# A change to a kernel

A Trainium2 kernel in raw Bass. Each change is traced through the code before it is run; then its result is given, and at the end why.

## The inputs

From the reference program:

~~~python
D_MODEL = 1024
BATCH = 1
SEQ = 128
DEPTH = 1
DEC_BATCH = 1
DEC_SEQ = 512
PAST_LEN = 128
GRID_W = 64
EPS = 1e-6
HY_CH = 512
HY_SHORT = 3
HY_EMB = 33
HY_FILT_HID = 64
HY_MIN_DECAY = math.log(1e-2) / 1.5
HY_MAX_DECAY = math.log(1e-2) / 0.3
GLA_HEADS = 4
GLA_DK = 64
GLA_DV = 128
GLA_KEY = GLA_HEADS * GLA_DK
GLA_VAL = GLA_HEADS * GLA_DV
GLA_RANK = 16
GLA_GATE_NORM = 16.0
GLA_CHUNK = 64
MIX_W = HY_CH + GLA_VAL
IN_COLS = 3 * HY_CH + 2 * GLA_KEY + 2 * GLA_VAL + 2 * GLA_RANK
PEER_HEADS = 8
PEER_NKEYS = 128
PEER_EXPERTS = PEER_NKEYS * PEER_NKEYS
PEER_DQ = 256
PEER_TOPK = 16
PEER_BLOCK = 128
kernel_name = "hyena_gla_peer_diffusion_step"
~~~

The reference program's inputs, by name, type and shape:

~~~text
x_prompt: float32 [1, 128, 1024]
x_sample: float32 [1, 512, 1024]
state_gla: float32 [1, 1, 2, 4, 64, 128]
c: float32 [1, 1024]
c_ctx: float32 [1024]
w_ada: float32 [1, 1024, 6144]
b_ada: float32 [1, 6144]
norm_pre1: float32 [1, 1024]
norm_post1: float32 [1, 1024]
norm_pre2: float32 [1, 1024]
norm_post2: float32 [1, 1024]
w_in: float32 [1, 1024, 3104]
hy_conv_w: float32 [1, 3, 1536]
hy_conv_b: float32 [1, 1536]
hf_w1: float32 [1, 33, 64]
hf_b1: float32 [1, 64]
hf_w2: float32 [1, 64, 64]
hf_b2: float32 [1, 64]
hf_w3: float32 [1, 64, 1024]
hf_freq: float32 [1, 64]
hy_bias: float32 [1, 512]
gla_w2_f: float32 [1, 16, 256]
gla_b_f: float32 [1, 256]
gla_w2_b: float32 [1, 16, 256]
gla_b_b: float32 [1, 256]
gla_norm: float32 [1, 128]
w_out: float32 [1, 1024, 1024]
peer_wq: float32 [1, 1024, 2048]
peer_keys: float32 [1, 8, 2, 128, 128]
peer_u: float32 [1, 16384, 1024]
peer_v: float32 [1, 16384, 1024]
~~~

## The kernel

This version passes the check below. Parts that the changes do not touch are left out, as marked.

~~~python
import math
from contextlib import ExitStack
import numpy as np
import concourse.bass as bass
from concourse import mybir
ALU = mybir.AluOpType
ACT = mybir.ActivationFunctionType
AX_X = mybir.AxisListType.X
F32 = mybir.dt.float32
F32R = mybir.dt.float32r
U32 = mybir.dt.uint32
U16 = mybir.dt.uint16
BF16 = mybir.dt.bfloat16
P = 128
D = 1024
KD = D // P
LP, LS = 128, 512
T = LP + LS
TH = T // 2
NT = T // P
# ... lines 21 to 32 left out
PH, NKEYS, TOPK = 8, 128, 16
HP = 2 * PH
HK = PH * TOPK
NBLK = 128
# ... lines 37 to 47 left out
C_ALL = C_GB + 4
NADA = 12
# ... lines 50 to 56 stand in the diff
BLK_C = BLK_A + NTD * NB_B
RING = 8
R2 = 4
# ... lines 60 to 68 stand in the diff
MIX_ORDER = [("mix", 0), ("mix", 1), ("mix", 2), ("turn", 0), ("mix", 3), ("turn", 1), ("mix", 4), ("turn", 2),
             ("turn", 3), ("ada", 10), ("turn", 4), ("ada", 11)]
# ... lines 71 to 73 left out
def seq_of(tile):
    return 0 if tile == 0 else 1
# ... lines 76 to 82 stand in the diff
    with ctx:
        base = 16 * KiB + 256
        def at(name, kib, shape, dt=F32):
            return nc.alloc_sbuf_tensor_at(name, shape, dt, offset=int(base + kib * KiB))
        def sem(name):
            return ctx.enter_context(nc.semaphore(name))
# ... lines 89 to 125 left out
        mix_sb = at("mix_sb", 148, [P, NT, D])
        diag = at("diag", 168, [P, 2, 512])
        sq_scr = at("sq_scr", 172, [P, D])
        h2T = at("h2T", 128, [P, KD, T])
        scores = at("scores", 148, [P, NT, HP, NKEYS])
        keysT = at("keysT", 188, [P, HP, NKEYS])
# ... lines 132 to 138 stand in the diff
        cols_hk = at("cols_hk", 28, [P, 3, TD])
# ... lines 140 to 160 stand in the diff
        vlo = at("vlo", 187, [P, R2, D], F32R)
        vgat = at("vgat", 40, [P, GSLOT, D])
        y0 = at("y0", 56, [P, D])
        x1b = at("x1b", 60, [P, NT, D])
        yout = at("yout", 80, [P, NT, D])
# ... lines 166 to 171 left out
        ident = small("ident", [P, 128])
# ... lines 173 to 200 left out
        selw = at("selw", 188, [P, NT, 3, HK])
        work = at("work", 140, [P, 10, HK])
        itopf = at("itopf", 145, [P, HP, 16])
        ps = ctx.enter_context(nc.psum_tensor("ps", [P, 8, 512], F32))
        order = ["fa_p", "fa_s", "ada0", "fb_p", "fb_s", "ada1", "adc0", "ada2"]
# ... lines 206 to 220 left out
        order += [f"kv{c}{d}" for c, d in KV_ORDER]
        for c in range(NT):
            order += [f"at{c}0", f"at{c}1"] + {0: ["ada8"], 1: ["ada9"], 2: ["adc8"], 3: ["adc9"]}.get(c, [])
            order += [f"o{c - 1}"] if c else []
        order += [f"o{NT - 1}"]
        order += [f"gr0{s}{h}" for s in range(2) for h in range(2)]
# ... lines 227 to 233 stand in the diff
                order += [f"gr1{s}{h_}" for s in range(2) for h_ in range(2)]
            else:
                order += [f"sc{h-1}p", f"sc{h-1}s"]
        order += [f"sc{HP-1}p", f"sc{HP-1}s"]
        unit = {u: n for n, u in enumerate(order)}
# ... lines 239 to 246 left out
        def wait_unit(eng, u):
            eng.wait_ge(bank_full, unit[u] + 1)
        def drain_of(u):
            return drained[unit[u] % 8]
        def wait_drained(eng, u):
            eng.wait_ge(drained[unit[u] % 8], unit[u] // 8 + 1)
# ... lines 253 to 307 left out
        h2lo_ready = sem("h2lo_ready")
# ... lines 309 to 319 left out
        def last_unit(l):
            kind, i = l
# ... lines 322 to 335 left out
        x1_stored = sem("x1_stored")
        ld_x1 = sem("ld_x1")
        idx_ready = sem("idx_ready")
        u_gathered = [sem(f"u_gathered{b}") for b in range(GSLOT)]
        v_gathered = [sem(f"v_gathered{b}") for b in range(GSLOT)]
        dot_done = sem("dot_done")
        dots_gelu = sem("dots_gelu")
        w0_ready = sem("w0_ready")
        y0_zero = sem("y0_zero")
        v_added = sem("v_added")
# ... lines 346 to 353 left out
        gelu_done = sem("gelu_done")
        topk_exp_in = sem("topk_exp_in")
        topk_exp = sem("topk_exp")
# ... lines 357 to 369 stand in the diff
        w_ready = sem("w_ready")
        whi_ready = sem("whi_ready")
        wlo_ready = sem("wlo_ready")
        y_ssq = sem("y_ssq")
        y_ms = sem("y_ms")
        y_rt = sem("y_rt")
# ... lines 376 to 383 stand in the diff
                body(it, False, *more)
        def y_bank(t):
# ... lines 386 to 388 left out
        def _(sp_):
# ... lines 390 to 399 left out
            def load_w(l):
                kind, i = l
# ... lines 402 to 441 left out
            sp_.dma_start(x_dram.rearrange("(t p) d -> p t d", p=P), x_sb[:]).then_inc(x1_stored, 16)
            load_w(loads[-1])
            def load_u(n, slot):
                sp_.dma_start(uraw[:, slot], u_t[bass.ds(n, 1)].rearrange("o p k e -> p (o k) e")
# ... lines 446 to 452 stand in the diff
                load_u(n, n)
            def step_a(it, first):
# ... lines 455 to 466 left out
            def step_b(it, first):
                for b in range(NB_B):
                    n = it * NB_B + b + BLK_A
                    store_a(n, b % 4)
                    sp_.wait_ge(uhi_ready, n + 1)
                    sp_.wait_ge(ulo_ready, n + 1)
                    load_u(n + 4, b % 4)
                    if b == 0 and not first:
                        store_g(it * 2 - 1, 1, 1)
                    elif b == HALF:
                        store_g(it * 2, 0, 1)
                    elif b % HALF == HALF - 1:
                        half = b // HALF
                        sp_.wait_ge(gate_staged, it * 32 + 16 * (half + 1))
                        store_g(it * 2 + half, half, 0)
            loop(sp_, NTD, step_b)
            store_g(NTD * 2 - 1, 1, 1)
            def load_2(n):
                b = n % R2
# ... lines 486 to 499 stand in the diff
                store_a(n, n % 4)
                if n + 4 < NBLK:
# ... lines 502 to 504 left out
                if n == BLK_C + 4:
                    for b in range(2):
                        sp_.wait_ge(g_stored[b], 32 * NTD)
                    for b in range(4):
                        sp_.wait_ge(a_stored[b], 16 * (BLK_C // 4))
# ... lines 510 to 512 left out
            for b in range(4):
                sp_.wait_ge(a_stored[b], 16 * (NBLK // 4))
# ... lines 515 to 519 left out
            sp_.wait_ge(h_full, NBLK)
# ... lines 521 to 526 left out
        def _(pe):
            def rows(t):
                return slice(t * P, (t + 1) * P)
            def transposes(u, pieces):
                wait_bank_free(pe, u)
                for j, a in enumerate(pieces):
                    last = pe.transpose(bank(u, j * P, (j + 1) * P), a, ident[:])
                last.then_inc(bank_full, 1)
            def both(up, us, m, pieces, wait=None):
                wait_bank_free(pe, up)
# ... lines 537 to 631 left out
            for c in range(CT):
                cc = slice(c * P, (c + 1) * P)
                up, us = f"yi{c}p", f"yi{c}s"
                wait_bank_free(pe, up)
                pe.matmul(bank(up, 0, LP), Yc[:, 0, cc], tabp[:, 2], start=True, stop=False)
                pe.matmul(bank(up, 0, LP), Yn[:, 0, cc], tabp[:, 3], start=False, stop=True).then_inc(bank_full, 1)
# ... lines 638 to 724 left out
            for kind, t in MIX_ORDER:
# ... lines 726 to 733 left out
                elif kind == "ada":
                    ada(t)
                else:
                    pe.wait_ge(xn2_ready, t + 1)
                    for h in range(2):
# ... lines 739 to 746 stand in the diff
                wait_drained(pe, f"q{h}s")
                wait_bank_free(pe, f"sc{h}p")
                pe.matmul(bank(f"sc{h}p", 0, NKEYS), qbuf[:, h % 2, 0:LP], keysT[:, h, :], start=True, stop=True
# ... lines 750 to 755 left out
            def three_parts(ua, ub, whi_, wlo_):
                wait_bank_free(pe, ua)
                wait_bank_free(pe, ub)
                for k in range(KD):
                    for j, (w, h) in enumerate(((whi_, h2hi), (whi_, h2lo), (wlo_, h2hi))):
                        st, en = k == 0 and j == 0, k == KD - 1 and j == 2
                        first = pe.matmul(bank(ua, 0, TH), w[:, k, :], h[:, k, 0:TH], start=st, stop=en)
                        last = pe.matmul(bank(ub, 0, TH), w[:, k, :], h[:, k, TH:T], start=st, stop=en)
                first.then_inc(bank_full, 1)
                last.then_inc(bank_full, 1)
            pe.wait_ge(h2lo_ready, NT)
# ... lines 767 to 775 left out
            for b in range(8):
                pe.wait_ge(drained[b], len([u for u in order if unit[u] % 8 == b]))
            def first_products(n, b, first, beside=None):
                pe.wait_ge(uhi_ready, n + 1)
                pe.wait_ge(ulo_ready, n + 1)
                if not (first and b < 4):
                    pe.wait_ge(gelu_done, n - 3)
# ... lines 783 to 789 stand in the diff
                    if beside:
                        beside(k)
            def step_a(it, first):
                for b in range(4):
                    first_products(it * 4 + b, b, first)
            def slots_to_rows(d):
                if d >= NTD:
                    return
                pe.wait_ge(sel_ready, d + 1)
                if d >= 2:
                    pe.wait_ge(cl_drained, d - 1)
                for j in range(3):
                    last = pe.transpose(ps[:, 6 + d % 2, j * P:(j + 1) * P], selw[:, 1 + d, j, :], ident[:])
                last.then_inc(cl_full, 1)
# ... lines 804 to 810 stand in the diff
                        tok = it * P + q
                        quad = q // 4
                        if q % 4 == 0 and not (first and quad < 4):
                            pe.wait_ge(gate_staged, it * 32 + quad - 3)
                        pe.wait_ge(onehot_ready, tok + 1)
                        if k == 0:
# ... lines 817 to 824 stand in the diff
                pe.wait_ge(vhi_ready, n + 1)
                pe.wait_ge(whi_ready, n + 1)
                pe.wait_ge(vlo_ready, n + 1)
                pe.wait_ge(wlo_ready, n + 1)
# ... lines 829 to 834 left out
            def step_2(it, first):
                for b in range(R2):
                    second_ready(it * R2 + b)
                    for t in range(1, NT):
                        if first and b == 0 and t == 1:
                            pe.wait_ge(gate_staged, TD // 4)
                        if first and b == 0 and t == 3:
                            pe.wait_ge(gelu_done, NBLK)
                        last = second_products(b, t, first and b == 0, False)
                    last.then_inc(s2_used, 1)
# ... lines 845 to 854 left out
        def _(dve):
            chain = [0]
            def seq(ins):
                chain[0] += 1
                ins.then_inc(seq_dve, 1)
                dve.wait_ge(seq_dve, chain[0])
            def rsqrt_mean(row, n, width, ms, rt, parts=1):
# ... lines 862 to 864 left out
                dve.tensor_scalar(v, v, 1.0 / width, EPS, ALU.mult, ALU.add).then_inc(ms, 1)
# ... lines 866 to 873 left out
            for layer, (name, b) in enumerate((("fa", 0), ("fb", 1))):
                for s in "ps":
# ... lines 876 to 878 left out
                    dve.tensor_scalar(ft[:, 0, c0:c1], bank(u, 0, c1 - c0)[0:HID], hfc[:, b:b + 1], hfc[:, 2:3],
                                      ALU.add, ALU.mult).then_inc(drain_of(u), 1)
# ... lines 881 to 887 left out
            def modulation(i):
# ... lines 889 to 891 left out
                dve.tensor_tensor(mod[:, 4 * i:4 * i + 4, :], seq_pair,
                                  colv[:, C_BADA + 4 * i:C_BADA + 4 * i + 4].unsqueeze(2).broadcast_to([P, 4, 2]),
                                  ALU.add).then_inc(drain_of(u), 1)
# ... lines 895 to 898 left out
            for t in range(NT):
# ... lines 900 to 907 left out
                dve.tensor_tensor(km[:, t], ytmp[:, 0], ytmp[:, 1], ALU.subtract).then_inc(kpm_ready, 1)
# ... lines 909 to 1100 left out
            def rsqrt_of(v, ms, rt, n):
                dve.tensor_scalar(v, v, 1.0 / D, EPS, ALU.mult, ALU.add).then_inc(ms, 1)
                dve.wait_ge(rt, n)
                seq(dve.reciprocal(v, v))
            def mixed(t):
# ... lines 1106 to 1110 left out
                dve.tensor_tensor(x_sb[:, t], x_sb[:, t], mix_sb[:, t], ALU.add).then_inc(x1_ready, 1)
# ... lines 1112 to 1140 left out
            pos = work[:, 1].bitcast(U32)
            def best_experts(t):
                val4 = sval[:, t].rearrange("p (h w) k -> p h w k", w=2)
                seq(dve.tensor_copy(itopf[:], sidx[:, t]))
                off = 0
                for a0, na, nb in CAND:
                    last = dve.tensor_tensor(cand[:, :, off:off + na * nb].rearrange("p h (a b) -> p h a b", b=nb),
                                             val4[:, :, 0, a0:a0 + na].unsqueeze(3).broadcast_to([P, PH, na, nb]),
                                             val4[:, :, 1, 0:nb].unsqueeze(2).broadcast_to([P, PH, na, nb]), ALU.add)
                    off += na * nb
                seq(last)
                for h in range(PH):
                    c_ = cand[:, h]
                    b0, b1 = best[:, 16 * h:16 * h + 8], best[:, 16 * h + 8:16 * h + 16]
                    seq(dve.max(b0, c_))
                    seq(dve.match_replace(crep[:], b0, c_, NEG))
                    dve.max_index(pos[:, 16 * h:16 * h + 8], b0, c_)
                    seq(dve.max(b1, crep[:]))
                    seq(dve.max_index(pos[:, 16 * h + 8:16 * h + 16], b1, crep[:]))
                bv = best.rearrange("p (h k) -> p h k", k=TOPK)
                seq(dve.tensor_tensor(selw[:, t, 2].rearrange("p (h k) -> p h k", k=TOPK), bv,
                                      bv[:, :, 0:1].broadcast_to([P, PH, TOPK]), ALU.subtract))
                sh = [work[:, 2 + j].bitcast(U32) for j in range(4)]
                ra, rb, tmp = work[:, 6], work[:, 7], work[:, 8]
                for j in range(4):
                    last = dve.tensor_scalar(sh[j], pos, 4 - j, None, ALU.logical_shift_right)
                seq(last)
                seq(dve.scalar_tensor_tensor(ra, sh[1], -2.0, sh[0], ALU.add, ALU.max))
                seq(dve.scalar_tensor_tensor(ra, sh[2], -8.0, ra, ALU.add, ALU.max))
                seq(dve.scalar_tensor_tensor(ra, sh[3], -24.0, ra, ALU.add, ALU.max))
                seq(dve.tensor_scalar(rb, ra, 8.0, 16.0, ALU.mult, ALU.add))
                seq(dve.scalar_tensor_tensor(rb, ra, 16.0, rb, ALU.mult, ALU.min))
                for m, c in ((4.0, 32.0), (2.0, 48.0)):
                    seq(dve.tensor_scalar(tmp, ra, m, c, ALU.mult, ALU.add))
                    seq(dve.tensor_tensor(rb, rb, tmp, ALU.min))
                seq(dve.tensor_tensor(rb, pos, rb, ALU.subtract))
                i4 = itopf[:].rearrange("p (h w) k -> p h w k", w=2)
                for j, rank in enumerate((ra, rb)):
                    seq(dve.tensor_tensor(oneh[:], rank.unsqueeze(2).broadcast_to([P, HK, 16]),
                                          iota[:, 0:16].unsqueeze(1).broadcast_to([P, HK, 16]), ALU.is_equal))
                    o4 = oneh[:].rearrange("p (h k) a -> p h k a", k=TOPK)
                    seq(dve.tensor_tensor(o4, o4, i4[:, :, j, :].unsqueeze(2).broadcast_to([P, PH, TOPK, 16]), ALU.mult))
                    seq(dve.tensor_reduce(selw[:, t, j], oneh[:], AX_X, ALU.add))
            dve.wait_ge(h2lo_ready, NT)
            dve.wait_ge(stored, 16)
            for h in range(HP):
                up, us = f"sc{h}p", f"sc{h}s"
                wait_unit(dve, up)
                dve.tensor_copy(scores[:, 0, h], bank(up, 0, NKEYS)).then_inc(drain_of(up), 1)
                wait_unit(dve, us)
                dve.tensor_copy(scores[:, 1:NT, h], bank(us).rearrange("p (t n) -> p t n", n=NKEYS)).then_inc(drain_of(us), 1)
                wait_drained(dve, up)
                wait_drained(dve, us)
# ... lines 1194 to 1206 stand in the diff
            for t in range(NT):
                ev = selw[:, t, 2].rearrange("p (h k) -> p h k", k=TOPK)
                seq(dve.tensor_reduce(work[:, 2, 0:PH], ev, AX_X, ALU.add))
# ... lines 1210 to 1216 stand in the diff
            for d in range(NTD):
                dd = slice(d * P, (d + 1) * P)
                dve.wait_ge(cl_full, d + 1)
                c3 = cols_hk[:, 0:3, dd]
                dve.tensor_copy(c3, ps[:, 6 + d % 2, 0:3 * P].rearrange("p (j n) -> p j n", j=3)).then_inc(cl_drained, 1)
                dve.wait_ge(cl_drained, d + 1)
            dve.wait_ge(x1_stored, 16)
            dve.wait_ge(ulo_ready, BLK_A + 1)
            def split_u(n, b):
                dve.wait_ge(uhi_ready, n + 1)
# ... lines 1227 to 1246 stand in the diff
                        dve.wait_ge(onehot_used, q + 1 - RING)
                    dve.tensor_scalar(eA[:, q % RING], iota[:], cols_hk[:, 0, q:q + 1], cols_hk[:, 2, q:q + 1],
# ... lines 1249 to 1294 stand in the diff
                rsqrt_of(v, y_ms, y_rt, n + 1)
                y_ = y0[:] if t == 0 else ps[:, y_bank(t):y_bank(t) + 2, :].rearrange("p a e -> p (a e)")
                seq(dve.scalar_tensor_tensor(yout[:, t], y_, v, g2row[:, seq_of(t)], ALU.mult, ALU.mult))
                dve.tensor_tensor(yout[:, t], yout[:, t], x1b[:, t], ALU.add).then_inc(y_fin, 1)
# ... lines 1299 to 1302 left out
        def _(act):
            chain = [0]
            def seq(ins):
                chain[0] += 1
                ins.then_inc(seq_act, 1)
                act.wait_ge(seq_act, chain[0])
            def move(u, dst, src=None, func=ACT.Copy, **kw):
                wait_unit(act, u)
                act.activation(dst, bank(u) if src is None else src, func, **kw).then_inc(drain_of(u), 1)
# ... lines 1312 to 1397 left out
            def mixed(t):
                for h in range(2):
# ... lines 1400 to 1402 left out
                    act.activation(mix_sb[:, t, h * 512:(h + 1) * 512], bank(u), ACT.Copy).then_inc(drain_of(u), 1)
# ... lines 1404 to 1411 left out
            def turned(t):
                for h in range(2):
                    wait_drained(act, f"tr2_{t}{h}")
                act.activation(h2hi[:, :, t * P:(t + 1) * P], h2T[:, :, t * P:(t + 1) * P], ACT.Copy).then_inc(h2hi_ready, 1)
            for kind, t in MIX_ORDER:
                if kind == "ada":
                    mod_row(t)
# ... lines 1419 to 1425 stand in the diff
                    wait_w(act, l)
                if h >= 2:
                    wait_unit(act, f"q{h - 2}s")
                act.activation(qwhi[:, h % 2], wtile(l)[:, :, (h % 4) * P:(h % 4 + 1) * P], ACT.Copy).then_inc(qwhi_ready, 1)
            act.wait_ge(h2lo_ready, NT)
            split_q(0)
            for h in range(HP):
# ... lines 1433 to 1436 left out
                for a, s in enumerate("ps"):
                    u = f"q{h}{s}"
# ... lines 1439 to 1444 stand in the diff
                    act.wait_ge(h_full, n - 1)
                    act.wait_ge(ulo_ready, n - 1)
                act.activation(uhi[:, b % 2], uraw[:, b % 4], ACT.Copy).then_inc(uhi_ready, 1)
            def n_round(n, b):
                return (n - b % 4) * 4 + 16
            def gelu(n, b, first):
# ... lines 1451 to 1457 stand in the diff
                gelu(n, b, first)
            def stage(it, b, first):
                for quad in range(QB * b, QB * b + QB):
# ... lines 1461 to 1464 left out
                    act.activation(gst[:, half, :, off:off + 4], ps[:, 4 + quad % 4, :].rearrange("p (q i) -> p i q", q=4),
                                   ACT.Copy).then_inc(gate_staged, 1)
            def slot_keys(m):
                act.wait_ge(cl_drained, m // NB_B + 1)
                if m >= 2:
                    act.wait_ge(onehot_used, TB * (m - 1))
                for k in range(TB):
                    q = TB * m + k
# ... lines 1473 to 1483 stand in the diff
                for b in range(4):
                    pair(it * 4 + b, b, False, False)
            for n in range(BLK_A - 4, BLK_A):
                if n == BLK_A - 2:
                    act.wait_ge(topk_exp_in, 1)
                    act.activation(selw[:, :, 2], selw[:, :, 2], ACT.Exp).then_inc(topk_exp, 1)
# ... lines 1490 to 1531 stand in the diff
                else:
                    act.wait_ge(y_tile, t)
                y_ = y0[:] if t == 0 else ps[:, y_bank(t):y_bank(t) + 2, :].rearrange("p a e -> p (a e)")
                act.activation(junk[:], y_, ACT.Square, accum_out=stat[:, 0, t:t + 1]).then_inc(y_ssq, 1)
# ... lines 1536 to 1538 left out
        def _(pool):
# ... lines 1540 to 1547 left out
            for t in range(NT):
                tt = slice(t * P, (t + 1) * P)
                pool.wait_ge(h2hi_ready, t + 1)
                pool.tensor_tensor(h2lo[:, :, tt], h2T[:, :, tt], h2hi[:, :, tt].bitcast(F32), ALU.subtract).then_inc(h2lo_ready, 1)
            for h in range(HP):
# ... lines 1553 to 1556 left out
                pool.tensor_tensor(qwlo[:, h % 2], wtile(l)[:, :, (h % 4) * P:(h % 4 + 1) * P], qwhi[:, h % 2].bitcast(F32),
                                   ALU.subtract).then_inc(qwlo_ready, 1)
            def split_u(n, b, first):
                pool.wait_ge(uhi_ready, n + 1)
                if not (first and b < 2):
                    pool.wait_ge(h_full, n - 1)
                pool.tensor_tensor(ulo[:, b % 2], uraw[:, b % 4], uhi[:, b % 2].bitcast(F32), ALU.subtract).then_inc(ulo_ready, 1)
# ... lines 1564 to 1582 stand in the diff
                step_u(it, False)
            pool.wait_ge(x1_stored, 16)
            pool.wait_ge(idx_ready, 1)
            for k in range(GSLOT):
                gather_u(k)
# ... lines 1588 to 1597 stand in the diff
            for k in range(GSLOT, HK):
# ... lines 1599 to 1615 left out
    C, S = tables(LS)
    fwd = np.stack([C, S], 1).reshape(4, P, 2, LS).transpose(1, 0, 2, 3)
    inv = np.stack([C.T / LS, S.T / LS], 1).reshape(4, P, 2, LS).transpose(1, 0, 2, 3)
    C, S = tables(LP)
# ... lines 1620 to 1657 left out
        args.append(nc.dram_tensor(name, shape, F32, kind="ExternalOutput").ap())
# ... lines 1659 to 1665 left out
~~~

## The check

Each version is built for the chip and then run in the instruction-level simulator with its race detector on. The run must end, and the outputs must be finite and agree with the reference within bounds. A version can fail by a data race, a semaphore race, a deadlock, NaN or inf, wrong values, a read of memory that it has not written, or a refusal by the build. The simulator fills memory that was never written with NaN and refuses most reads of bytes that still belong to an earlier tile.

## Change 1, to the kernel above

~~~diff
--- before.py
+++ after.py
@@ -50,7 +50,9 @@
 ADA_1, ADA_2 = 4, 10
 TD = T - P
 NTD = TD // P
-BLK_A = 40
+TU = NT - 1
+TA = TD - P
+BLK_A = 52
 NB_B = 16
 QB = P // 4 // NB_B
 TB = 4 * QB
@@ -60,9 +62,32 @@
 GSLOT = 4
 THALF = P // 2
 NHALF = TD // THALF
+POOL_FROM = 24
+NDOT = 2 * HK
+U_LAST = 44
 DOTS_B = 2
-DOTS_IT = DOTS_B * NB_B
-POOL_FROM = 8
+DOTS_C = 3
+GELU_U = U_LAST + 1
+TURN_U = U_LAST + 2
+TURN_BANK = (BLK_A + TURN_U + 2) % 4
+def dots_before(n):
+    m = n - BLK_A
+    if m <= U_LAST:
+        return -(-HK * m // (U_LAST + 1))
+    if n <= BLK_C:
+        return HK + DOTS_B * (m - U_LAST - 1)
+    d = dots_before(BLK_C)
+    if n <= NBLK:
+        return d + DOTS_C * (n - BLK_C)
+    return min(NDOT, d + DOTS_C * (NBLK - BLK_C) + 3 * (n - NBLK) // 2)
+def dots_at(n):
+    return range(dots_before(n), dots_before(n + 1))
+GELU_P = next(n for n in range(NBLK) if dots_before(NBLK + n) == NDOT) + 1
+V_FROM = GELU_P + 2
+def values_before(n):
+    return max(0, -(-HK * (n - V_FROM) // (NBLK - V_FROM)))
+def values_at(n):
+    return range(values_before(n), values_before(n + 1))
 T_EARLY = 4
 CAND = [(0, 2, 16), (2, 2, 8), (4, 4, 4), (8, 8, 2)]
 NCAND = sum(na * nb for _, na, nb in CAND)
@@ -76,7 +101,7 @@
 def bass_hybrid_layer(nc, x, cvec, w_ada, w_in, w_out, w_q, cols, hfcols, hf_w1, hf_w2, hf_w3,
                       gla_w2, gnorm, state, keys_t, u_t, u_rows, v_tab, zfeat, decay, tab_fwd, tab_inv, tab_p,
                       masks, ident_d, iota_d, out, out_state):
-    a_dram = nc.dram_tensor("gelu_scratch", [NBLK, P, TD], F32, kind="Internal").ap()
+    a_dram = nc.dram_tensor("gelu_scratch", [P, NBLK, TA], F32, kind="Internal").ap()
     g_dram = nc.dram_tensor("gate_scratch", [NHALF, P, NBLK, THALF], F32, kind="Internal").ap()
     x_dram = nc.dram_tensor("residual_scratch", [T, D], F32, kind="Internal").ap()
     ctx = ExitStack()
@@ -132,7 +157,7 @@
         qbuf = at("qbuf", 28, [P, 2, T])
         qwhi = at("qwhi", 128, [P, 2, KD, 128], F32R)
         qwlo = at("qwlo", 136, [P, 2, KD, 128], F32R)
-        srep = at("srep", 147.5, [P, NKEYS])
+        srep = at("srep", 201, [P, NKEYS])
         crep = at("crep", 128, [P, NCAND])
         cand = at("cand", 129, [P, PH, NCAND])
         oneh = at("oneh", 132, [P, HK, 16])
@@ -140,21 +165,20 @@
         uraw = at("uraw", 80, [P, 4, KD, 128])
         uhi = at("uhi", 96, [P, 2, KD, 128], F32R)
         ulo = at("ulo", 104, [P, 2, KD, 128], F32R)
-        aout = at("aout", 112, [P, 4, TD])
+        aout = at("aout", 112, [P, 4, TA])
         eA = at("eA", 122, [P, RING, 128])
         eB = at("eB", 126, [P, 2, TB, 128])
         gst = at("gst", 139, [P, 2, 128, 64])
         ugat = at("ugat", 0, [P, GSLOT, D])
-        junk = at("junk", 16, [P, D])
-        h2row = at("h2row", 36, [P, D])
-        idx0 = at("idx0", 120, [P, HK], U32)
-        dots = at("dots", 120.5, [P, DOTS_IT])
-        acur = at("acur", 120.625, [P, DOTS_IT])
-        w0 = at("w0", 121, [P, HK])
-        gate0 = at("gate0", 121.5, [P, HK])
-        vraw = at("vraw", 122, [P, 4, D])
-        ain = at("ain", 139, [P, 4, TD])
-        gin = [at(f"gin{b}", k, [P, NHALF, R2, THALF]) for b, k in enumerate((147, 112))]
+        junk = at("junk", 134, [P, D])
+        h2row = [at("h2row_u", 36, [P, D]), at("h2row_p", 16, [P, D])]
+        h2turn = at("h2turn", 144, [P, D])
+        idxs = at("idxs", 118, [P, 2, HK], U32)
+        dots = at("dots", 119, [P, 2, HK])
+        gate_s = at("gate_s", 120, [P, 2, HK])
+        vraw = [at(f"vraw{b}", k, [P, D]) for b, k in enumerate((122, 126, 130, 28))]
+        ain = [at(f"ain{b}", k, [P, R2, TA]) for b, k in enumerate((139, 96))]
+        gin = [at(f"gin{b}", k, [P, NHALF, R2, THALF]) for b, k in enumerate((147, 104))]
         whi = at("whi", 155, [P, R2, TD], F32R)
         wlo = at("wlo", 163, [P, R2, TD], F32R)
         vhi = at("vhi", 171, [P, R2, D], F32R)
@@ -227,7 +251,7 @@
         order += [f"ot{c}" for c in range(NT)]
         for kind, t in MIX_ORDER:
             order += {"mix": [f"mx0{t}", f"mx1{t}"], "turn": [f"tr2_{t}0", f"tr2_{t}1"], "ada": [f"ada{t}"]}[kind]
-        order += ["adc10", "adc11", "hr0", "hr1"]
+        order += ["adc10", "adc11"] + [f"h{x}{h}" for x in "up" for h in range(2)]
         for h in range(HP):
             order += [f"q{h}p", f"q{h}s"]
             if h == 0:
@@ -357,13 +381,16 @@
         sel_ready = sem("sel_ready")
         cl_full = sem("cl_full")
         cl_drained = sem("cl_drained")
+        h2row_ready = sem("h2row_ready")
+        w_turned = sem("w_turned")
+        w_taken = sem("w_taken")
         onehot_ready = sem("onehot_ready")
         onehot_j_ready = sem("onehot_j_ready")
         onehot_used = sem("onehot_used")
         gate_full = sem("gate_full")
         gate_staged = sem("gate_staged")
         v_landed = [sem(f"v_landed{b}") for b in range(4)]
-        a_landed = [sem(f"a_landed{b}") for b in range(4)]
+        a_landed = [sem(f"a_landed{b}") for b in range(2)]
         g_landed = [sem(f"g_landed{b}") for b in range(2)]
         vhi_ready = sem("vhi_ready")
         vlo_ready = sem("vlo_ready")
@@ -376,8 +403,7 @@
         y_fin = sem("y_fin")
         stored = sem("stored")
         assert len(loads) % 3 == 0
-        assert BLK_A % 4 == 0 and BLK_C % 4 == 0 and BLK_C + 8 < NBLK and DOTS_IT * NTD == HK
-        IT_2 = NBLK // TOPK
+        assert BLK_A % 4 == 0 and BLK_C % 4 == 0 and BLK_C + 8 < NBLK and TURN_U + 1 == (NTD - 1) * NB_B - 1
         def loop(eng, n, body, *more):
             body(0, True, *more)
             with eng.Fori(1, n) as it:
@@ -446,7 +472,7 @@
                               ).then_inc(u_landed[slot], 16)
             def store_a(n, slot):
                 sp_.wait_ge(gelu_done, n + 1)
-                sp_.dma_start(a_dram[bass.ds(n, 1)].rearrange("o p t -> p (o t)"), aout[:, slot]
+                sp_.dma_start(a_dram[:, bass.ds(n, 1), :].rearrange("p o t -> p (o t)"), aout[:, slot]
                               ).then_inc(a_stored[slot], 16)
             wait_unit(sp_, last_unit(loads[-3]))
             for n in range(4):
@@ -486,14 +512,14 @@
                 if n >= R2:
                     sp_.wait_ge(vhi_ready, n - R2 + 1)
                     sp_.wait_ge(vlo_ready, n - R2 + 1)
-                sp_.dma_start(vraw[:, b], v_tab[n * P:(n + 1) * P, :]).then_inc(v_landed[b], 16)
-                if n >= R2:
-                    sp_.wait_ge(whi_ready, n - R2 + 1)
-                    sp_.wait_ge(wlo_ready, n - R2 + 1)
-                sp_.dma_start(ain[:, b], a_dram[n]).then_inc(a_landed[b], 16)
+                sp_.dma_start(vraw[b][:], v_tab[n * P:(n + 1) * P, :]).then_inc(v_landed[b], 16)
             def load_gates(m):
                 if m >= 2:
                     sp_.wait_ge(w_ready, R2 * (m - 1))
+                sp_.dma_start(ain[m % 2][:].rearrange("p i t -> p (i t)"),
+                              a_dram[:, R2 * m:R2 * (m + 1), :].rearrange("p i t -> p (i t)")).then_inc(a_landed[m % 2], 16)
+                if m >= 2:
+                    sp_.wait_ge(wlo_ready, R2 * (m - 1))
                 sp_.dma_start(gin[m % 2][:].rearrange("p c i t -> p c (i t)"),
                               g_dram[:, :, R2 * m:R2 * (m + 1), :].rearrange("c p i t -> p c (i t)")).then_inc(g_landed[m % 2], 16)
             for n in range(BLK_C, NBLK):
@@ -739,8 +765,9 @@
                         transposes(f"tr2_{t}{h}", [mix_sb[:, t, (4 * h + j) * P:(4 * h + j + 1) * P] for j in range(4)])
             for i in range(ADA_2, NADA):
                 ada_cols(i)
-            for h in range(2):
-                transposes(f"hr{h}", [h2T[:, 4 * h + j, 0:P] for j in range(4)])
+            for x, t in (("u", TU), ("p", 0)):
+                for h in range(2):
+                    transposes(f"h{x}{h}", [h2T[:, 4 * h + j, rows(t)] for j in range(4)])
             pe.wait_ge(ld_keys, 16)
             def key_scores(h):
                 wait_drained(pe, f"q{h}p")
@@ -783,7 +810,7 @@
                 for k in range(KD):
                     parts = ((uhi, h2hi), (uhi, h2lo), (ulo, h2hi))
                     for j, (w, h) in enumerate(parts):
-                        last = pe.matmul(ps[:, b % 4, :], w[:, b % 2, k, :], h[:, k, LP:T],
+                        last = pe.matmul(ps[:, b % 4, 0:TA], w[:, b % 2, k, :], h[:, k, LP:LP + TA],
                                          start=(k == 0 and j == 0), stop=(k == KD - 1 and j == 2))
                     if k == KD - 1:
                         last.then_inc(h_full, 1)
@@ -804,7 +831,7 @@
             loop(pe, BLK_A // 4 - 1, step_a)
             for n in range(BLK_A - 4, BLK_A):
                 first_products(n, n % 4, False, slots_to_rows if n == BLK_A - 1 else None)
-            def step_b(it, first):
+            def step_b(it, first, turn_after=None, take_before=None):
                 for b in range(NB_B):
                     def gate_matrix(k):
                         q = 4 * QB * b + k
@@ -817,8 +844,16 @@
                             pe.wait_ge(onehot_j_ready, it * NB_B + b + 1)
                         o_ = ps[:, 4 + quad % 4, (q % 4) * P:(q % 4 + 1) * P]
                         pe.matmul(o_, eB[:, b % 2, k], eA[:, q % RING], start=True, stop=True).then_inc(onehot_used, 1)
+                    if b == take_before:
+                        pe.wait_ge(w_taken, 1)
                     first_products(it * NB_B + b + BLK_A, b, False, gate_matrix)
-            loop(pe, NTD, step_b)
+                    if b == turn_after:
+                        pe.wait_ge(w0_ready, 1)
+                        pe.wait_ge(gelu_done, BLK_A + TURN_U - 1)
+                        pe.transpose(ps[:, TURN_BANK, 0:P], dots[:, 0, :], ident[:]).then_inc(w_turned, 1)
+            loop(pe, NTD - 2, step_b)
+            step_b(NTD - 2, False, TURN_U % NB_B)
+            step_b(NTD - 1, False, take_before=(TURN_U + 2) % NB_B)
             for n in range(BLK_C, NBLK):
                 first_products(n, n % 4, False)
             def second_ready(n):
@@ -1194,13 +1229,15 @@
                 for t in range(T_EARLY):
                     best_keys(t, h)
             wait_gate_rows(1)
-            best_experts(0)
-            seq(dve.scalar_tensor_tensor(work[:, 9], selw[:, 0, 0], float(NKEYS), selw[:, 0, 1], ALU.mult, ALU.add))
-            dve.tensor_copy(idx0[:], work[:, 9]).then_inc(idx_ready, 1)
             for t in range(T_EARLY, NT):
                 for h in range(HP):
                     best_keys(t, h)
-            for t in range(1, NT):
+            dve.wait_ge(h2row_ready, 1)
+            for x, t in enumerate((TU, 0)):
+                best_experts(t)
+                seq(dve.scalar_tensor_tensor(work[:, 9], selw[:, t, 0], float(NKEYS), selw[:, t, 1], ALU.mult, ALU.add))
+                dve.tensor_copy(idxs[:, x], work[:, 9]).then_inc(idx_ready, 1)
+            for t in range(1, TU):
                 best_experts(t)
             dve.sem_inc(topk_exp_in, 1)
             dve.wait_ge(topk_exp, 1)
@@ -1210,7 +1247,10 @@
                 seq(dve.reciprocal(work[:, 2, 0:PH], work[:, 2, 0:PH]))
                 norm = work[:, 2, 0:PH].unsqueeze(2).broadcast_to([P, PH, TOPK])
                 if t == 0:
-                    seq(dve.tensor_tensor(gate0[:].rearrange("p (h k) -> p h k", k=TOPK), ev, norm, ALU.mult))
+                    seq(dve.tensor_tensor(gate_s[:, 1].rearrange("p (h k) -> p h k", k=TOPK), ev, norm, ALU.mult))
+                elif t == TU:
+                    dve.tensor_tensor(gate_s[:, 0].rearrange("p (h k) -> p h k", k=TOPK), ev, norm, ALU.mult).then_inc(sel_ready, 1)
+                    dve.wait_ge(sel_ready, t)
                 else:
                     dve.tensor_tensor(ev, ev, norm, ALU.mult).then_inc(sel_ready, 1)
                     dve.wait_ge(sel_ready, t)
@@ -1227,20 +1267,21 @@
                 dve.wait_ge(h_full, n - 1)
                 dve.tensor_tensor(ulo[:, b % 2], uraw[:, b % 4], uhi[:, b % 2].bitcast(F32), ALU.subtract).then_inc(ulo_ready, 1)
             def dot(g):
-                r, k = g // DOTS_IT, g % DOTS_IT
-                if k == 0 and r:
-                    dve.wait_ge(dots_gelu, r)
+                x, k = g // HK, g % HK
                 if g:
                     dve.wait_ge(dot_done, g)
                 dve.wait_ge(u_gathered[g % GSLOT], 16 * (g // GSLOT + 1))
-                dve.tensor_tensor_reduce(junk[:], ugat[:, g % GSLOT], h2row[:], 1.0, 0.0, ALU.mult, ALU.add,
-                                         dots[:, k:k + 1]).then_inc(dot_done, 1)
-            def slot_weights(r):
-                hk = slice(r * DOTS_IT, (r + 1) * DOTS_IT)
-                dve.wait_ge(dots_gelu, r + 1)
-                dve.tensor_tensor(w0[:, hk], acur[:], gate0[:, hk], ALU.mult).then_inc(w0_ready, 1)
+                dve.tensor_tensor_reduce(junk[:], ugat[:, g % GSLOT], h2row[x][:], 1.0, 0.0, ALU.mult, ALU.add,
+                                         dots[:, x, k:k + 1]).then_inc(dot_done, 1)
+            def slot_weights(x):
+                dve.wait_ge(dots_gelu, x + 1)
+                dve.tensor_tensor(dots[:, x], dots[:, x], gate_s[:, x], ALU.mult).then_inc(w0_ready, 1)
             for n in range(BLK_A, BLK_C):
                 m = n - BLK_A
+                if m == TURN_U + 1:
+                    dve.wait_ge(w_turned, 1)
+                    dve.tensor_copy(cols_hk[:, 2, TA:TD], ps[:, TURN_BANK, 0:P]).then_inc(w_taken, 1)
+                    dve.wait_ge(w_taken, 1)
                 for k in range(TB):
                     q = TB * m + k
                     if q >= RING:
@@ -1249,46 +1290,50 @@
                                       ALU.is_equal, ALU.mult).then_inc(onehot_ready, 1)
                     if k == 4:
                         split_u(n + 1, n + 1)
-                if m % NB_B == 2 and m >= NB_B:
-                    slot_weights(m // NB_B - 1)
-                for e in range(DOTS_B):
-                    dot(DOTS_B * m + e)
-            for n in range(BLK_C + 1, NBLK):
-                split_u(n, n)
-            def weight(it, b):
-                s, m = b % R2, b // R2
-                dve.wait_ge(a_landed[s], it * 64 + 16 * (m + 1))
-                dve.wait_ge(g_landed[m % 2], it * 32 + 16 * (m // 2 + 1))
-                a_ = ain[:, s].rearrange("p (c t) -> p c t", t=THALF)
-                dve.tensor_tensor(a_, a_, gin[m % 2][:, :, s], ALU.mult).then_inc(w_ready, 1)
-            def low_parts(n, s):
+                if m == TURN_U:
+                    slot_weights(0)
+                for g in dots_at(n):
+                    dot(g)
+            for n in range(BLK_C, NBLK):
+                if n + 1 < NBLK:
+                    split_u(n + 1, n + 1)
+                for g in dots_at(n):
+                    dot(g)
+            def weight(n):
+                s, m = n % R2, n // R2
+                if s == 0:
+                    dve.wait_ge(a_landed[m % 2], 16 * (m // 2 + 1))
+                    dve.wait_ge(g_landed[m % 2], 16 * (m // 2 + 1))
+                g_ = gin[m % 2][:, 0:TA // THALF, s]
+                dve.tensor_tensor(g_, g_, ain[m % 2][:, s].rearrange("p (c t) -> p c t", t=THALF), ALU.mult).then_inc(w_ready, 1)
+            def low_parts(n):
+                s = n % R2
                 dve.wait_ge(vhi_ready, n + 1)
-                dve.tensor_tensor(vlo[:, s], vraw[:, s], vhi[:, s].bitcast(F32), ALU.subtract).then_inc(vlo_ready, 1)
+                dve.tensor_tensor(vlo[:, s], vraw[s][:], vhi[:, s].bitcast(F32), ALU.subtract).then_inc(vlo_ready, 1)
                 dve.wait_ge(whi_ready, n + 1)
-                dve.tensor_tensor(wlo[:, s], ain[:, s], whi[:, s].bitcast(F32), ALU.subtract).then_inc(wlo_ready, 1)
-            def add_value(it, b, first):
-                n = it * TOPK + b
-                s = b % GSLOT
-                dve.wait_ge(v_gathered[s], it * 64 + 16 * (b // GSLOT + 1))
-                if first and b == 0:
-                    dve.tensor_scalar(y0[:], vgat[:, s], w0[:, 0:1], None, ALU.mult).then_inc(v_added, 1)
+                dve.tensor_tensor(wlo[:, s].rearrange("p (c t) -> p c t", t=THALF), gin[n // R2 % 2][:, :, s],
+                                  whi[:, s].bitcast(F32).rearrange("p (c t) -> p c t", t=THALF), ALU.subtract).then_inc(wlo_ready, 1)
+            def add_value(g):
+                s = g % GSLOT
+                dve.wait_ge(v_gathered[s], 16 * (g // GSLOT + 1))
+                if g == 0:
+                    dve.wait_ge(w0_ready, 2)
+                    dve.tensor_scalar(y0[:], vgat[:, s], dots[:, 1, 0:1], None, ALU.mult).then_inc(v_added, 1)
                 else:
-                    dve.wait_ge(v_added, n)
-                    dve.scalar_tensor_tensor(y0[:], vgat[:, s], w0[:, bass.ds(n, 1)], y0[:], ALU.mult, ALU.add
+                    dve.wait_ge(v_added, g)
+                    dve.scalar_tensor_tensor(y0[:], vgat[:, s], dots[:, 1, g:g + 1], y0[:], ALU.mult, ALU.add
                                              ).then_inc(v_added, 1)
-            def step_2(it, first, last):
-                for b in range(TOPK):
-                    n = it * TOPK + b
-                    if not (last and b == TOPK - 1):
-                        weight(it, b + 1)
-                    low_parts(n, b % R2)
-                    add_value(it, b, first)
-            slot_weights(NTD - 1)
-            weight(0, 0)
-            step_2(0, True, False)
-            with dve.Fori(1, IT_2 - 1) as it:
-                step_2(it, False, False)
-            step_2(IT_2 - 1, False, True)
+            weight(0)
+            for n in range(NBLK):
+                if n + 1 < NBLK:
+                    weight(n + 1)
+                low_parts(n)
+                for g in dots_at(NBLK + n):
+                    dot(g)
+                if n == GELU_P + 1:
+                    slot_weights(1)
+                for g in values_at(n):
+                    add_value(g)
             def finish(n, t):
                 dve.wait_ge(y_ssq, n + 1)
                 v = stat[:, 0, t:t + 1]
@@ -1419,7 +1464,11 @@
                 else:
                     (mixed if kind == "mix" else turned)(t)
             for h in range(2):
-                move(f"hr{h}", h2row[:, h * 512:(h + 1) * 512])
+                move(f"hu{h}", h2row[0][:, h * 512:(h + 1) * 512])
+            act.wait_ge(h2lo_ready, NT)
+            wait_unit(act, "hp1")
+            for h in range(2):
+                move(f"hp{h}", h2turn[:, h * 512:(h + 1) * 512])
             def split_q(h):
                 l = ("q", 512 * (h // 4))
                 if h % 4 == 0:
@@ -1439,6 +1488,9 @@
                     move(u, qbuf[:, h % 2, a * TH:(a + 1) * TH], bank(u, 0, TH))
                 if h == 0:
                     gate_rows(1)
+            wait_drained(act, "hp1")
+            act.wait_ge(x1_stored, 16)
+            act.activation(h2row[1][:], h2turn[:], ACT.Copy).then_inc(h2row_ready, 1)
             def split_u(n, b, first):
                 act.wait_ge(u_landed[b % 4], n_round(n, b))
                 if not (first and b < 2):
@@ -1451,7 +1503,7 @@
                 act.wait_ge(h_full, n + 1)
                 if not first:
                     act.wait_ge(a_stored[b % 4], (n - b % 4) * 4)
-                act.activation(aout[:, b % 4], ps[:, b % 4, :], ACT.Gelu_apprx_tanh).then_inc(gelu_done, 1)
+                act.activation(aout[:, b % 4], ps[:, b % 4, 0:TA], ACT.Gelu_apprx_tanh).then_inc(gelu_done, 1)
             split_u(0, 0, True)
             def pair(n, b, first, first_split):
                 split_u(n + 1, b + 1, first_split)
@@ -1473,11 +1525,9 @@
                     last = act.activation(eB[:, m % 2, k], iota[:], ACT.Abs, bias=cols_hk[:, 1, q:q + 1], scale=-1.0)
                 seq(last)
                 act.activation(eB[:, m % 2], eB[:, m % 2], ACT.Relu, bias=1.0, scale=-1.0).then_inc(onehot_j_ready, 1)
-            def slot_gelu(r, first):
-                act.wait_ge(dot_done, DOTS_IT * (r + 1))
-                if not first:
-                    act.wait_ge(w0_ready, r)
-                act.activation(acur[:], dots[:], ACT.Gelu_apprx_tanh).then_inc(dots_gelu, 1)
+            def slot_gelu(x):
+                act.wait_ge(dot_done, HK * (x + 1))
+                act.activation(dots[:, x], dots[:, x], ACT.Gelu_apprx_tanh).then_inc(dots_gelu, 1)
             for b in range(4):
                 pair(b, b, True, b == 0)
             with act.Fori(1, BLK_A // 4 - 1) as it:
@@ -1490,42 +1540,41 @@
                 if n == BLK_A - 1:
                     slot_keys(0)
                 pair(n, n % 4, False, False)
-            def step_b(it, first, second):
+            def step_b(it, first):
                 for b in range(NB_B):
                     n = it * NB_B + b + BLK_A
                     split_u(n + 1, b + 1, False)
-                    if b == 0 and not first:
-                        slot_gelu(it - 1, second)
+                    if n == BLK_A + GELU_U:
+                        slot_gelu(0)
                     if n + 1 < BLK_C:
                         slot_keys(n + 1 - BLK_A)
                     stage(it, b, first)
                     gelu(n, b, False)
             for it in range(NTD):
-                step_b(it, it == 0, it == 1)
-            def high_v(n, s, pos, first):
-                if not first:
+                step_b(it, it == 0)
+            def high_v(n):
+                s = n % R2
+                if n >= R2:
                     act.wait_ge(s2_used, n - R2 + 1)
-                act.wait_ge(v_landed[s], pos)
-                act.activation(vhi[:, s], vraw[:, s], ACT.Copy).then_inc(vhi_ready, 1)
-            def high_w(n, s):
+                act.wait_ge(v_landed[s], 16 * (n // R2 + 1))
+                act.activation(vhi[:, s], vraw[s][:], ACT.Copy).then_inc(vhi_ready, 1)
+            def high_w(n):
                 act.wait_ge(w_ready, n + 1)
-                act.activation(whi[:, s], ain[:, s], ACT.Copy).then_inc(whi_ready, 1)
+                act.activation(whi[:, n % R2].rearrange("p (c t) -> p c t", t=THALF), gin[n // R2 % 2][:, :, n % R2], ACT.Copy
+                               ).then_inc(whi_ready, 1)
             for n in range(BLK_C, NBLK):
                 if n + 1 < NBLK:
                     split_u(n + 1, (n + 1) % 4, False)
-                if n == BLK_C + 1:
-                    slot_gelu(NTD - 1, False)
                 if n == NBLK - 1:
                     for b in range(R2):
-                        high_v(b, b, 16, True)
+                        high_v(b)
                 gelu(n, n % 4, False)
-            def step_2(it, first):
-                for b in range(TOPK):
-                    n = it * TOPK + b
-                    if not (first and b < R2):
-                        high_v(n, b % R2, it * 64 + 16 * (b // R2 + 1), False)
-                    high_w(n, b % R2)
-            loop(act, IT_2, step_2)
+            for n in range(NBLK):
+                if n >= R2:
+                    high_v(n)
+                high_w(n)
+                if n == GELU_P:
+                    slot_gelu(1)
             for t in range(NT):
                 if t == 0:
                     act.wait_ge(v_added, HK)
@@ -1564,19 +1613,17 @@
             def step_u(it, first):
                 for b in range(4):
                     split_u(it * 4 + b, b, first)
-            def gather_u(k):
-                if k >= HK:
-                    return
-                if k >= GSLOT:
-                    pool.wait_ge(dot_done, k - GSLOT + 1)
-                pool.indirect_dma_start(out=ugat[:, k % GSLOT], out_offset=None, in_=u_rows,
-                                        in_offset=bass.IndirectOffsetOnAxis(ap=idx0[:, k:k + 1], axis=0)
-                                        ).then_inc(u_gathered[k % GSLOT], 16)
+            def gather_u(g):
+                if g >= GSLOT:
+                    pool.wait_ge(dot_done, g - GSLOT + 1)
+                pool.indirect_dma_start(out=ugat[:, g % GSLOT], out_offset=None, in_=u_rows,
+                                        in_offset=bass.IndirectOffsetOnAxis(ap=idxs[:, g // HK, g % HK:g % HK + 1], axis=0)
+                                        ).then_inc(u_gathered[g % GSLOT], 16)
             def gather_v(k):
                 if k >= GSLOT:
                     pool.wait_ge(v_added, k - GSLOT + 1)
                 pool.indirect_dma_start(out=vgat[:, k % GSLOT], out_offset=None, in_=v_tab,
-                                        in_offset=bass.IndirectOffsetOnAxis(ap=idx0[:, k:k + 1], axis=0)
+                                        in_offset=bass.IndirectOffsetOnAxis(ap=idxs[:, 1, k:k + 1], axis=0)
                                         ).then_inc(v_gathered[k % GSLOT], 16)
             step_u(0, True)
             with pool.Fori(1, POOL_FROM // 4) as it:
@@ -1588,10 +1635,9 @@
             with pool.Fori(POOL_FROM // 4, BLK_A // 4) as it:
                 step_u(it, False)
             split_u(BLK_A, 0, False)
-            for n in range(NTD * NB_B):
-                if n:
-                    for e in range(DOTS_B):
-                        gather_u(DOTS_B * (n - 1) + e + GSLOT)
+            pool.wait_ge(idx_ready, 2)
+            for g in range(GSLOT, NDOT):
+                gather_u(g)
             pool.wait_ge(h_full, NBLK)
             for k in range(GSLOT):
                 gather_v(k)
~~~

### Trace

1. Diff hunks, in order.
- Constants: BLK_A 52, TU=4, TA=384, NDOT=256; U_LAST, TURN and GELU/V schedules; two assert terms dropped.
- a_dram becomes [P,NBLK,TA]; srep moves to 201.
- Buffers: aout shrinks; junk, h2row pair, h2turn, idxs, dots, gate_s, vraw list, ain pair and gin[1] are placed anew.
- Units hr0/hr1 become hu0, hu1, hp0, hp1.
- New semaphores h2row_ready, w_turned, w_taken; a_landed has two.
- SP: store_a, load_2 and load_gates.
- PE: new transposes, a 384-column moving operand, step_b with a turn into TURN_BANK.
- DVE: expert order, gate_s, dots, turn copy, second phase unrolled.
- ACT: hu/hp moves, h2row copy, slot_gelu in place, high_v/high_w.
- Pool: gathers from g=4 to 255.

2. Constants. NT=5, NTD=4, TB=8, BLK_C=52+64=116. The assert gives TURN_U+1=47 and 3*16-1=47. dots_before(97)=128, dots_before(116)=128+2*19=166, dots_before(128)=166+36=202. Reaching 256 needs 3k//2>=54, so k=36, GELU_P=37, V_FROM=39. values_before(128)=128, so every slot is added once.

3. Space, in KiB. aout is 112–118, idxs 118–119, dots 119–120, gate_s 120–121, eA 122–126, eB 126–134, junk 134–138, gst 139–203. ain[0] is 139–145, gin[0] 147–155, ain[1] 96–102 and gin[1] 104–112 (over uhi and ulo), vraw[3] 28–32 (over cols_hk 28–34). h2turn 144–148 lies over the end of h2T (128–148), work[:,8:10], itopf and the old srep.

4. Does h2turn overwrite h2T while someone reads it? ACT first takes `act.wait_ge(h2lo_ready, NT)` (Pool finished) and `wait_unit(act, "hp1")` (PE finished all four units). qwlo ends at 144. DVE touches work and itopf only in best_experts, after `dve.wait_ge(h2row_ready, 1)`. ACT increments that only on the copy out of h2turn. The body of best_keys is left out; its moved srep explains the one overlap it would have had. Early tenants of 201 are also unprinted.

5. PE now reads tile 4 of h2T for hu, where it once read tile 0. Does `wait_bank_free` cover it? Eight units before hu0 is tr2_30, so it does not cover tr2_40 or tr2_41. The preceding `ada_cols(i)` for i=11 transposes the row of ada 11. ACT makes that row by mod_row(11), after `turned(4)`, which does `wait_drained(act, f"tr2_{t}{h}")`. The wait inside ada_cols is left out, but it must follow that row, and the drain of tile 4 precedes it. No printed line contradicts this order.

6. h2row[1] at 16–20 lies on the region that used to hold junk after x_sb. `act.wait_ge(x1_stored, 16)` precedes the write. SP issues that store before the last weight load, so no cycle forms. The two added units shift banks of later units by two; waits and drains are computed from `unit`, so they follow.

7. Top-k. idx_ready reaches 1 with TU's indices and 2 with tile 0's. Pool takes its first four gathers after 1, from `idxs[:, 0]`, and the rest after `pool.wait_ge(idx_ready, 2)`. DVE needs nothing before those counts that Pool issues behind its waits for them. Tile 4's selw weight stays an unnormalised exponential; slots_to_rows copies it to cols_hk[:,2,384:512], which must be replaced before use.

8. The replacement. TURN_BANK=(52+46+2)%4=0. Bank 0's previous owner is block 96; `pe.wait_ge(gelu_done, 97)` means its gelu is complete. The next owner is block 100, m=48, it=3, b=0, where take_before is 48%16=0 and PE waits w_taken. DVE reads bank 0 while PE fills bank 3 with block 99, so there is no bank conflict. DVE writes cols_hk at m=47; its first use is q=384, m=48, after `dve.wait_ge(w_taken, 1)`. ACT reads only column 1.

9. Can that sequence lock? Dots 0..127 end at m=44. ACT at m=45 first splits block 98, then waits dot_done 128, then issues slot_keys(46). DVE at m=45 needs uhi_ready 99, already given by that split. At m=46 DVE finishes one-hots 368..375 and slot_weights(0), giving w0_ready 1. PE needs ulo of block 98 (DVE, m=45) and those one-hots, then transposes. DVE at m=47 waits w_turned with nothing owed to PE before it. It proceeds. PE's two static step_b calls follow Fori trip 1, so it runs 0,1,2,3.

10. Splits: Pool does 52, DVE 53..116 in the first loop and 117..127 in the next, none repeated.

11. Arithmetic for tile 4. whi copies all eight 64-token pieces from gin. weight() multiplies only the first six by ain; the other two carry gelu(dot)*gate already. Views [P,8,64] agree in shape for whi and wlo. All 512 columns of whi are written.

12. Second-phase reuse. load_gates(m) waits w_ready 4(m-1) before rewriting ain[m%2] and wlo_ready 4(m-1) before gin[m%2]. The wlo wait covers ACT's read too, as wlo follows whi_ready. For m=2, wlo_ready 4 needs vraw 0..3 and gates 0 and 1 only. Could SP's new wlo wait stall load_2? The calling loop is left out; if it requests gates m at block 4(m-1) or later, blocks through 4m-5 are already loaded.

13. ain[1] and gin[1] over uhi and ulo: the old gin[1] lay on aout, so its load had to follow the last stores. The printed waits `a_stored[b] >= 16*(NBLK//4)` imply gelu_done 128 and h_full 128, hence PE has left uhi and ulo. vraw[3] over cols_hk: vraw[0] already needed eA finished; the BLK_C+4 store waits imply the gate products, thus the one-hots, ended. The exact call lines are unseen.

14. Second-phase ends. DVE finishes dots at n=35; ACT does slot_gelu(1) after high_w(37), which needs only w_ready 38 from DVE's n=36. DVE waits for it at n=38, after low_parts(38), whose whi_ready 39 comes after the gelu on ACT. ACT at n=38 needs weight(38), issued at n=37. No cycle. Values start at n=39 with w0_ready 2. Pool's vgat gathers wait h_full 128, and y0 follows them.

15. Operand rules: the fp32 transpose of dots goes to PSUM, GpSimd touches SBUF only, and the moving operand is 384 columns, inside the one-bank limit the Trainium skill gives on its PSUM page. yout tile 4 covers ain[1], but DVE is past its last weight by then.

16. Weighing: no fault follows from the printed lines. The riskiest access is the bank 0 transpose with the cols_hk overwrite, closed by `pe.wait_ge(w_taken, 1)` and the gelu_done 97 wait. What remains open is early use of 201 and the unseen SP calling loop. The forecast is a pass.

Verdict before the run: it passes the check (chance of passing: 77 in 100).

### Result

The version passed the check. It also gave the right result on a Trainium2 chip.

## Why change 1 passed

A near version failed with a data race:

~~~text
RaceCondition: Single-core race (core 0)
READ(dots_113) without proper synchronization with prior op WRITE(dots_113) which is DVE instruction #2390, but this READ is only synchronized with DVE instructions through #2387.
Prior Instruction I-11974 : DVE TensorTensor wait:S[dots_gelu]>=2 out=[dt.float32@dots_113_set+128:[[256, 128], [1, 128]]] in=[dt.float32@dots_113_set+128:[[256, 128], [1, 128]], dt.float32@gate_s_114_set+128:[[256, 128], [1, 128]]] op=AluOpType.mult  update:S[w0_ready]++1
[cut]
~~~

From that version to this one:

~~~diff
--- before.py
+++ after.py
@@ -1318,4 +1318,5 @@
                 dve.wait_ge(v_gathered[s], 16 * (g // GSLOT + 1))
                 if g == 0:
+                    dve.wait_ge(w0_ready, 2)
                     dve.tensor_scalar(y0[:], vgat[:, s], dots[:, 1, 0:1], None, ALU.mult).then_inc(v_added, 1)
                 else:
~~~

The easiest break is the tile 0 weights, now held in place. `slot_weights(1)` rewrites `dots[:, 1]` on DVE at n = 38, and `add_value(0)` at n = 39 reads `dots[:, 1, 0:1]` as a pointer scalar on the same engine. `dve.wait_ge(w0_ready, 2)` orders the two: the second increment comes only when the second `slot_weights` completes. Later reads chain on `v_added`.

The near version lacks exactly that line. Its message names the multiply that waits `S[dots_gelu]>=2` as the unsynchronized write, #2390. The reader's text is cut; likely it is the `tensor_scalar` for g = 0. The limit #2387 fits the code: `low_parts(39)` waits `whi_ready` 40, hence `w_ready` 40, hence `weight(39)`, issued before the two instructions of `low_parts(38)` and then the multiply.

The rule: issue order on VectorE does not make a same-engine read after write safe; a completion wait does. The Trainium skill's VectorE page says this, and the message enforces it. That page also measured that one intervening DVE op removed staleness; here three instructions intervene, and no chip run of the near version is shown.

The trace in hindsight. Step 14 touched the deciding place with "Values start at n=39 with w0_ready 2", but never asked whether the same-engine read needed that wait; step 16 ranked the bank 0 transpose as riskiest instead.

Step 1 is false in "two assert terms dropped": one, `DOTS_IT * NTD == HK`, went, and the `TURN_U` term came in. Step 15 is false in "yout tile 4 covers ain[1]": the tile is 96–100 KiB, `ain[1]` 96–102, so it covers four of six. Step 4 is false in "only in best_experts": the caller also writes `work[:, 9]`, and the normalising loop uses `work[:, 2, 0:PH]`, both after the same `h2row_ready` wait. Step 7 is loose in "slots_to_rows copies it to cols_hk": that function only transposes into PSUM, and DVE's `tensor_copy` into `c3` makes the copy.

Steps 4, 5, 12 and 13 rested partly on left-out lines (`best_keys`, `ada_cols`, the SP calling loop). The pass settles for the checker the early use of 201 and the loop's order.

To carry over. When a change makes a DVE result the pointer scalar of a later DVE instruction, find a wait that covers the producer's completion, or an explicit drain, before the first such read; waits on other engines may reach back only to earlier DVE instructions.
